# A change to a kernel

A Trainium2 kernel in raw Bass for eight cores. Each change is traced through the code before it is run; then its result is given, and at the end why.

## The inputs

From the reference program:

~~~python
D_MODEL = 1024
BATCH = 8
SEQ = 4096
DEPTH = 4
CHUNK = 64
MEM_TOKENS = 256
N_EVEN = (DEPTH + 1) // 2
N_ODD = DEPTH // 2
HGRN_HEADS = 4
HGRN_DK = 128
HGRN_DV = 128
HGRN_KEY = HGRN_HEADS * HGRN_DK
HGRN_VAL = HGRN_HEADS * HGRN_DV
SSD_HEADS = 8
SSD_HEADDIM = 64
SSD_DINNER = SSD_HEADS * SSD_HEADDIM
SSD_GROUPS = 2
SSD_STATE = 128
SSD_CONV = 4
SSD_CONV_CH = SSD_DINNER + 2 * SSD_GROUPS * SSD_STATE
AB_SPLIT_SIZES = (HGRN_KEY, HGRN_KEY, HGRN_VAL, HGRN_VAL, SSD_DINNER, SSD_CONV_CH, SSD_HEADS)
AB_IN = sum(AB_SPLIT_SIZES)
AB_OUT = HGRN_VAL + SSD_DINNER
CONF_KERNEL = 31
XATTN_HEADS = 4
XATTN_HD = D_MODEL // XATTN_HEADS
D_FF = 4 * D_MODEL
EPS = 1e-6
kernel_name = "hybrid_hgrn2_ssd_conformer_trunk"
def setup_inputs(seed: int = 0) -> dict:
    key = jax.random.key(seed)
    ks = iter(jax.random.split(key, 64))
    f32 = jnp.float32
    def nrm(shape, scale):
        return jax.random.normal(next(ks), shape, f32) * scale
    def gain(shape):
        return 1.0 + 0.02 * jax.random.normal(next(ks), shape, f32)
    D = D_MODEL
    dt0 = jnp.exp(jax.random.uniform(next(ks), (N_EVEN, SSD_HEADS), f32) * (jnp.log(0.1) - jnp.log(0.001)) + jnp.log(0.001))
    return {
        "x": nrm((BATCH, SEQ, D), 1.0),
        "mem": nrm((BATCH, MEM_TOKENS, D), 1.0),
        "mem_norm_w": gain((D,)),
        "norm_mix_w": gain((DEPTH, D)),
        "ab_w_in": nrm((N_EVEN, D, AB_IN), D ** -0.5),
        "hgrn_lb_logits": nrm((N_EVEN, HGRN_KEY), 0.5),
        "hgrn_out_norm_w": gain((N_EVEN, HGRN_VAL)),
        "ssd_conv_w": nrm((N_EVEN, SSD_CONV, SSD_CONV_CH), SSD_CONV ** -0.5),
        "ssd_conv_b": nrm((N_EVEN, SSD_CONV_CH), 0.02),
        "ssd_dt_bias": dt0 + jnp.log(-jnp.expm1(-dt0)),
        "ssd_a_log": jnp.log(jax.random.uniform(next(ks), (N_EVEN, SSD_HEADS), f32, 1.0, 16.0)),
        "ssd_d": gain((N_EVEN, SSD_HEADS)),
        "ssd_norm_w": gain((N_EVEN, SSD_DINNER)),
        "ab_w_out": nrm((N_EVEN, AB_OUT, D), AB_OUT ** -0.5),
        "cv_w_pw1": nrm((N_ODD, D, 2 * D), D ** -0.5),
        "cv_b_pw1": nrm((N_ODD, 2 * D), 0.02),
        "cv_w_dw": nrm((N_ODD, CONF_KERNEL, D), CONF_KERNEL ** -0.5),
        "cv_b_dw": nrm((N_ODD, D), 0.02),
        "cv_ln_w": gain((N_ODD, D)),
        "cv_ln_b": nrm((N_ODD, D), 0.02),
        "cv_w_pw2": nrm((N_ODD, D, D), D ** -0.5),
        "cv_b_pw2": nrm((N_ODD, D), 0.02),
        "norm_xattn_w": gain((DEPTH, D)),
        "xattn_wq": nrm((DEPTH, D, D), D ** -0.5),
        "xattn_wk": nrm((DEPTH, D, D), D ** -0.5),
        "xattn_wv": nrm((DEPTH, D, D), D ** -0.5),
        "xattn_wo": nrm((DEPTH, D, D), D ** -0.5),
        "norm_mlp_w": gain((DEPTH, D)),
        "mlp_w1": nrm((DEPTH, D, D_FF), D ** -0.5),
        "mlp_w2": nrm((DEPTH, D_FF, D), D_FF ** -0.5),
        "final_norm_w": gain((D,)),
    }
~~~

## The kernel

This version passes the check below. Parts that the changes do not touch are left out, as marked.

~~~python
import numpy as np
import concourse.bass as bass
import concourse.mybir as mybir
from concourse.bass_utils import run_bass_kernel_spmd
F32 = mybir.dt.float32
BF16 = mybir.dt.bfloat16
ALU = mybir.AluOpType
AF = mybir.ActivationFunctionType
ENGS = ("pe", "act", "dve", "pool", "sp")
D = 1024
T = 4096
TB = 512
NST = T // TB
KC = 8
MEM = 256
DFF = 4096
EPS = 1e-6
AB_IN = 3592
NTA, NTC, NQT, NRW, NYD, NSET, NSZ = 2, 1, 1, 2, 2, 2, 1
NXB, NVT, NPT, NMB = 1, 1, 1, 1
NBIAS, NAC = 100.0, 1
CBIAS = 0.0
VRK = "y"
RESERVE = 3
PRIO, PSC = 0, 29
UH = 30
UW = UH + T
RW = TB + 28
class Op:
    __slots__ = ("eng", "idx", "fn", "deps", "dma_waits", "signal", "val", "dma_sem")
    def __init__(self, eng, idx, fn):
        self.eng = eng
        self.idx = idx
        self.fn = fn
        self.deps = {}
        self.dma_waits = {}
        self.signal = False
        self.val = 0
        self.dma_sem = None
class VBank:
    def __init__(self, prog, key, kind):
        self.prog, self.key, self.kind = prog, key, kind
        self.phys = None
        prog.vbs[key] = self
    @property
    def ap(self):
        return self.prog.banks[0 if self.phys is None else self.phys]
    def __getitem__(self, i):
        return self.ap[i]
    def rearrange(self, *a, **k):
        return self.ap.rearrange(*a, **k)
class Prog:
# ... lines 53 to 83 left out
    def _bufname(k):
        return k[0] if isinstance(k, tuple) else k
    def _record(self, op, tok, reads, writes, after=()):
# ... lines 87 to 89 left out
        def add(t):
            if t is None:
                return
            if t[0] == "c":
# ... lines 94 to 157 left out
    DEF_W = {"pe": 256, "act": 384, "dve": 384, "pool": 512, "sp": 0}
    def op(self, eng, fn, reads=(), writes=(), w=None):
        writes = list(writes) + [k for k in reads if k in self.vbs and k not in writes]
        self.pending.append(("c", eng, None, fn, tuple(reads), tuple(writes), w, False, self._after(writes), self.bias))
        if self.read_hook is not None:
            self.read_hook(reads)
    def dma(self, eng, semname, fn, reads=(), writes=(), w=None, is_out=False, n=1):
        self.pending.append(("d", eng, (semname, n), fn, tuple(reads), tuple(writes), w, is_out, self._after(writes), self.bias))
    def vbank(self, kind):
        self.nvb += 1
        return VBank(self, ("vb", self.nvb), (self.stage, kind))
    def _after(self, writes):
        out = set()
        for k in writes:
            nm = self._bufname(k)
            if nm in self.olds and k not in self.begun:
                self.begun.add(k)
                out |= self.olds[nm]
        return out
    class _Fake:
        def __init__(self):
            self.call = None
        def __getattr__(self, name):
            def f(*a, **k):
                self.call = (name, a, k)
                return self
            return f
    @staticmethod
    def _fsize(ap):
        n = 1
        for d in ap.shape[1:]:
            n *= d
        return n
    ACT_CLS = None
    def _probe(self, fn):
        fk = Prog._Fake()
        fn(fk)
        return fk.call
    @staticmethod
    def _act_class(call):
        if call[0] != "activation":
            return None
        f = call[2].get("func")
        if f in (AF.Exp, AF.Ln):
            return "E"
        if f in (AF.Silu, AF.Tanh):
            return "U"
        if f == AF.Sigmoid:
            return "S"
        return None
# ... lines 208 to 231 left out
        sb = all(not x.tensor.name.startswith("ps") for x in srcs)
# ... lines 233 to 247 left out
    def _dense(aps):
        return all(x.ap[-1][0] == 1 for x in aps)
# ... lines 250 to 269 left out
    LAT = 0.2
    DMA_FIXED = 1.9
    DMA_RATE = 300e3
# ... lines 273 to 328 left out
        def lat(i):
            return self.DMA_FIXED + durs[i][1] / self.DMA_RATE if recs[i][0] == "d" else durs[i][1]
# ... lines 331 to 361 left out
        def bank_for(i):
            kd = self.vbs[head[i]].kind
            if not bank_free or turn[kd][-1] != i:
                return None
            if held[kd] > 0:
                reserve = sum(1 for x, c in kind_left.items() if x != kd and x[0] <= kd[0] and c > 0 and held[x] == 0)
                if len(bank_free) - min(reserve, RESERVE) < 1:
                    return None
            return min(bank_free, key=lambda x: (bank_free[x], x))
# ... lines 371 to 463 left out
    def _op_now(self, eng, fn, reads=(), writes=(), after=()):
        o = Op(eng, len(self.ops[eng]), fn)
        self.ops[eng].append(o)
        tok = ("c", eng, o.idx)
        self._record(o, tok, reads, writes, after)
        return tok
    def _dma_now(self, eng, semname, fn, reads=(), writes=(), after=()):
        semname, count = semname
        if semname not in self.dma_sems:
            self.dma_sems[semname] = [self.nc.alloc_semaphore("d_" + semname), 0]
# ... lines 474 to 482 left out
    def final_wait(self, eng, toks):
        self.flush()
        o = Op(eng, len(self.ops[eng]), None)
        self.ops[eng].append(o)
        for t in toks:
            if t[0] == "c":
                if o.deps.get(t[1], -1) < t[2]:
                    o.deps[t[1]] = t[2]
                    self.ops[t[1]][t[2]].signal = True
            else:
                if o.dma_waits.get(t[1], 0) < t[2]:
                    o.dma_waits[t[1]] = t[2]
    def emit(self):
        nc = self.nc
        for e in ENGS:
            if self.ops[e]:
                self.esem[e] = nc.alloc_semaphore("e_" + e)
# ... lines 500 to 534 left out
    def __init__(self, nc, P, base, size):
        self.nc, self.P = nc, P
        self.base, self.size = base, size
        self.live = []
        self.freed = []
        self.uid = 0
        self.peak_top = 0
    def alloc(self, name, shape, dtype):
        self.uid += 1
        nm = f"{name}_{self.uid}"
        esz = 4 if dtype == F32 else 2
        n = 1
        for s in shape[1:]:
            n *= s
        nbytes = (n * esz + 63) // 64 * 64
        off = 0
        for _, lo, ln in sorted(self.live, key=lambda x: x[1]):
            if lo - off >= nbytes:
                break
            off = max(off, lo + ln)
        assert off + nbytes <= self.size, f"SBUF arena overflow: {name} {off + nbytes} {self.size}"
        h = self.nc.alloc_sbuf_tensor_at(nm, list(shape), dtype, offset=self.base + off)
        olds = {x for x, lo, ln in self.freed if lo < off + nbytes and off < lo + ln}
        if olds:
            self.P.olds[nm] = olds
        self.live.append((nm, off, nbytes))
        self.peak_top = max(self.peak_top, sum(x[2] for x in self.live))
        return nm, h.ap()
    def mark(self):
        return [x[0] for x in self.live]
    def free(self, names):
        names = set(names)
        self.freed += [x for x in self.live if x[0] in names]
        self.live = [x for x in self.live if x[0] not in names]
    def release(self, mark, keep=()):
        keep = set(mark) | set(keep)
        self.free([x[0] for x in self.live if x[0] not in keep])
def _cols(v):
    v = np.asarray(v, np.float32)
    return np.ascontiguousarray(v.reshape(-1, 128).T)
def _rep(v):
    v = np.asarray(v, np.float32).reshape(1, -1)
    return np.ascontiguousarray(np.repeat(v, 128, axis=0))
# ... lines 578 to 582 left out
    def add(name, arr):
        off[name] = (cur[0], arr.shape[1])
        cols.append(arr)
        cur[0] += arr.shape[1]
# ... lines 587 to 615 left out
    return np.ascontiguousarray(np.concatenate(cols, axis=1)), off
def struct_consts():
    p = np.arange(128)[:, None]
    j = np.arange(128)[None, :]
    ident = (p == j).astype(np.float32)
    tri = (p <= j).astype(np.float32)
    scanmask = np.ones((128, 512), np.float32)
    scanmask[:, ::64] = 0.0
    ones = np.ones((128, 128), np.float32)
    id32 = (p % 32 == np.arange(32)[None, :]).astype(np.float32)
    pmask = ((p <= j) & (p // 64 == j // 64)).astype(np.float32)
    arr = np.concatenate([ident, tri, scanmask, ones, id32, pmask], axis=1)
    off = {"ident": (0, 128), "tri": (128, 128), "scanmask": (256, 512), "ones": (768, 128), "id32": (896, 32), "pmask": (928, 128)}
    return np.ascontiguousarray(arr), off
WEIGHT_NAMES = ["ab_w_in", "ab_w_out", "cv_w_pw1", "cv_w_pw2", "xattn_wq", "xattn_wk", "xattn_wv",
                "xattn_wo", "mlp_w1", "mlp_w2"]
WEIGHT_SHAPES = {"ab_w_in": [2, 1024, 3592], "ab_w_out": [2, 1024, 1024], "cv_w_pw1": [2, 1024, 2048],
# ... lines 633 to 635 left out
class Builder:
    def __init__(self, nc, coff, soff, ncc, nsc):
        self.nc = nc
        self.P = Prog(nc)
        P = self.P
        self.coff, self.soff = coff, soff
        self.xT = nc.dram_tensor("xT", [D, T], F32, kind="ExternalInput").ap()
        self.memT = nc.dram_tensor("memT", [D, MEM], F32, kind="ExternalInput").ap()
        self.cst_d = nc.dram_tensor("consts", [128, ncc], F32, kind="ExternalInput").ap()
        self.sct_d = nc.dram_tensor("sconsts", [128, nsc], F32, kind="ExternalInput").ap()
        self.W = {n: nc.dram_tensor(n, WEIGHT_SHAPES[n], F32, kind="ExternalInput").ap() for n in WEIGHT_NAMES}
        self.yT = nc.dram_tensor("yT", [D, T], F32, kind="ExternalOutput").ap()
        self.ud = nc.dram_tensor("uconv", [D, UW], BF16, kind="Internal").ap()
        self.scr = [nc.dram_tensor(f"scr{i}", [D, T], F32, kind="Internal").ap() for i in range(2)]
        total = nc.sbuf_bytes_remaining
        nsm = coff["_nsmall"][0]
        self.cst = nc.alloc_sbuf_tensor("cst", [128, nsm], F32).ap()
        self.sct = nc.alloc_sbuf_tensor("sct", [128, nsc], F32).ap()
        self.ones_bf = nc.alloc_sbuf_tensor("ones_bf", [128, 128], BF16).ap()
        self.ident_bf = nc.alloc_sbuf_tensor("ident_bf", [128, 128], BF16).ap()
        self.dv = nc.alloc_sbuf_tensor("derived", [128, 64], F32).ap()
        probe = nc.alloc_sbuf_tensor("arena_probe", [128, 16], F32)
        self.arena_base = nc.lookup_mloc(probe).addr + 64
        self.A = Arena(nc, P, self.arena_base, nc.SBUF_PARTITION_SIZE_BYTES - self.arena_base)
        self.banks = [nc.alloc_psum_tensor(f"ps{i}", [128, 512], F32).ap() for i in range(8)]
        P.banks = self.banks
# ... lines 662 to 666 left out
        P.read_hook = self._on_reads
# ... lines 668 to 671 left out
        P.op("dve", lambda e: e.tensor_copy(out=self.ident_bf, in_=self.S("ident")), reads=["sct"], writes=["ident_bf"])
    def C(self, name, lo=0, n=None):
        o, w = self.coff[name]
        if n is None:
            n = w - lo
        return self.cst[:, o + lo:o + lo + n]
    def S(self, name):
        o, w = self.soff[name]
        return self.sct[:, o:o + w]
    def bank(self):
        i = self.bank_i
        self.bank_i = (i + 1) % 5
        return ("ps", i), self.banks[i]
    def _on_reads(self, reads):
        for k in reads:
            if k in self.busy:
                self.busy[k] -= 1
                if self.busy[k] <= 0:
                    del self.busy[k]
    def gbank(self, n_reads=1):
        for d in range(8):
            i = (self.g_i + d) % 8
            if ("ps", i) not in self.busy:
                self.g_i = (i + 1) % 8
                self.busy[("ps", i)] = n_reads
                return ("ps", i), self.banks[i]
        raise RuntimeError("no free PSUM bank")
    def load_w(self, name, wd, kchunks, ncols, colblk=512, c0=0, defer=False):
        nm, w = self.A.alloc(name, [128, kchunks, ncols], BF16)
        src = wd.rearrange("(k p) n -> p k n", p=128)
        nblk = (ncols + colblk - 1) // colblk
        nk = (kchunks + 7) // 8
        def keys(col_lo, col_hi, k=None):
            bl = range(col_lo // colblk, (col_hi - 1) // colblk + 1)
            if k is None:
                return [(nm, b, kk) for b in bl for kk in range(nk)]
            return [(nm, b, k // 8) for b in bl]
        def issue():
            self._issue_w(nm, w, src, kchunks, ncols, colblk, c0, nblk)
        if defer:
            return w, keys, issue
        issue()
        return w, keys
    def _issue_w(self, nm, w, src, kchunks, ncols, colblk, c0, nblk):
        for b in range(nblk):
            lo = b * colblk
            hi = min(ncols, lo + colblk)
            kstep = max(1, min(kchunks, 8))
            for k0 in range(0, kchunks, kstep):
                self.wsem = (self.wsem + 1) % 8
                self.P.dma("pool", f"w{self.wsem}",
                           lambda e, lo=lo, hi=hi, k0=k0, kstep=kstep: e.dma_start(
                               out=w[:, k0:k0 + kstep, lo:hi], in_=src[:, k0:k0 + kstep, c0 + lo:c0 + hi]),
                           writes=[(nm, b, k0 // kstep)])
    def rms_rstd(self, x, xkey, n, sq, sqn, rstd, rstdn, ncols=TB, bankfn=None):
        P = self.P
        kb, ps = bankfn(1)
        P.bias = NBIAS
        for c in range(n):
            j = c % 2
            P.op("act", lambda e, c=c, j=j: e.activation(out=sq[:, j, 0:ncols], in_=x[:, c, 0:ncols], func=AF.Square),
                 reads=[xkey(c) if callable(xkey) else xkey], writes=[(sqn, j)])
            P.op("pe", lambda e, c=c, j=j: e.matmul(ps[:, 0:ncols], self.ones_bf, sq[:, j, 0:ncols], start=(c == 0), stop=(c == n - 1)),
                 reads=[(sqn, j), "ones_bf"], writes=[kb])
        P.op("act", lambda e: e.activation(out=rstd[:, 0:ncols], in_=ps[:, 0:ncols], func=AF.Ln, scale=1.0 / (n * 128), bias=EPS),
             reads=[kb], writes=[rstdn])
        P.op("act", lambda e: e.activation(out=rstd[:, 0:ncols], in_=rstd[:, 0:ncols], func=AF.Exp, scale=-0.5),
             reads=[rstdn], writes=[rstdn])
        P.bias = 0.0
    def make_h(self, x, xkey, gain, rstd, rstdn, hT, hTn, ncols=TB):
        self.P.bias = NBIAS
        for c in range(KC):
            self.P.op("dve", lambda e, c=c: e.scalar_tensor_tensor(
                out=hT[:, c, 0:ncols], in0=x[:, c, 0:ncols], scalar=gain[:, c:c + 1], in1=rstd[:, 0:ncols],
                op0=ALU.mult, op1=ALU.mult), reads=[xkey, rstdn, "cst"], writes=[(hTn, c)])
        self.P.bias = 0.0
    def proj(self, ps, kb, w, wkeys, col, hT, hTn, ncols=TB, m=128):
        for k in range(KC):
            self.P.op("pe", lambda e, k=k: e.matmul(ps[0:m, 0:ncols], w[:, k, col:col + m], hT[:, k, 0:ncols],
                                                     start=(k == 0), stop=(k == KC - 1)),
                      reads=wkeys(col, col + m) + [(hTn, k)], writes=[kb])
    def vproj(self, kind, w, wkeys, col, hT, hTn, ncols=TB):
        vb = self.P.vbank(kind)
        self.P.op("pe", lambda e: [e.matmul(vb[:, 0:ncols], w(k, col), hT[:, k, 0:ncols], start=(k == 0), stop=(k == KC - 1))
                                   for k in range(KC)],
                  reads=wkeys(col, col + 128) + [(hTn, k) for k in range(KC)], writes=[vb.key], w=8 * ncols)
        return vb
    def xstore(self, st, c, buf, bufname, sem):
        d = self.dst[c * 128:(c + 1) * 128, st * TB:(st + 1) * TB]
        self.P.dma("sp", sem, lambda e: e.dma_start(out=d, in_=buf), reads=[bufname], writes=[("dr", self.dst_id, st, c)],
                   is_out=(self.dst_id == "y"))
    def begin_stage(self, src, src_id, dst, dst_id):
        self.src, self.src_id, self.dst, self.dst_id = src, src_id, dst, dst_id
        self.mark = self.A.mark()
        self.P.stage += 1
    def end_stage(self):
        self.A.release(self.mark)
    def xload_keys(self, st):
        return [("dr", self.src_id, st, c) for c in range(KC)]
    def stage_mlp(self, l, src, src_id, dst, dst_id, fin=None):
        P, A = self.P, self.A
# ... lines 773 to 778 left out
        xn, xin = A.alloc("xin", [128, KC, TB], F32)
        sqn, sq = A.alloc("sq", [128, 2, TB], BF16)
        rn, rstd = A.alloc("rstd", [128, TB], F32)
        hn, hT = A.alloc("hT", [128, KC, TB], BF16)
        tn, tmp = A.alloc("tmp", [128, 2, TB], BF16)
        w2, k2 = self.load_w("w2", self.W["mlp_w2"][l], 32, D, colblk=1024)
        hidn, hid = A.alloc("hid", [128, 32, TB], BF16)
        xrn, xr = A.alloc("xr", [128, 2, TB], F32)
        if fin is not None:
            fsn, fsq = A.alloc("fsq", [128, 2, TB], BF16)
            frn, frstd = A.alloc("frstd", [128, TB], F32)
            fgain = self.C("g_fin")
        gain = self.C(f"g_mlp{l}")
        srcv = src.rearrange("(c p) t -> p c t", p=128)
        xri = 0
        def ld(st):
            P.dma("sp", "xin0", lambda e, st=st: e.dma_start(out=xin, in_=srcv[:, :, st * TB:(st + 1) * TB]),
                  reads=self.xload_keys(st), writes=[xn])
        ld(0)
        for st in range(NST):
            vr = P.vbank("r")
            self.rms_rstd(xin, xn, KC, sq, sqn, rstd, rn, bankfn=lambda n: (vr.key, vr))
            self.make_h(xin, xn, gain, rstd, rn, hT, hn)
            if st + 1 < NST:
                ld(st + 1)
            for f in range(32):
                ps = self.vproj("h", lambda k, c: w1[:, c // 512, k, c % 512:c % 512 + 128], lambda lo, hi: [(w1n, lo // 512)], f * 128, hT, hn)
                j = f % 2
                P.op("act", lambda e, ps=ps, j=j: e.activation(out=tmp[:, j, :], in_=ps[:, :], func=AF.Relu),
                     reads=[ps.key], writes=[(tn, j)])
                P.op("dve", lambda e, f=f, j=j: e.tensor_tensor(out=hid[:, f, :], in0=tmp[:, j, :], in1=tmp[:, j, :], op=ALU.mult),
                     reads=[(tn, j)], writes=[(hidn, f)])
            if fin is not None:
                vf = P.vbank("f")
            for o in range(KC):
                ps = P.vbank("o")
                for f0 in range(0, 32, 8):
                    P.op("pe", lambda e, f0=f0, o=o, ps=ps: [e.matmul(ps[:, :], w2[:, f, o * 128:(o + 1) * 128], hid[:, f, :],
# ... lines 817 to 820 left out
                P.dma("sp", f"xrl{j}", lambda e, st=st, o=o, j=j: e.dma_start(
                    out=xr[:, j, :], in_=src[o * 128:(o + 1) * 128, st * TB:(st + 1) * TB]),
                    reads=[("dr", src_id, st, o)], writes=[(xrn, j)])
                P.op("dve", lambda e, ps=ps, j=j: e.tensor_tensor(out=xr[:, j, :], in0=ps[:, :], in1=xr[:, j, :], op=ALU.add),
                     reads=[ps.key, (xrn, j)], writes=[(xrn, j)])
                self.xstore(st, o, xr[:, j, :], (xrn, j), f"xrs{j}")
                if fin is not None:
                    P.op("act", lambda e, j=j, o=o: e.activation(out=fsq[:, o % 2, :], in_=xr[:, j, :], func=AF.Square),
                         reads=[(xrn, j)], writes=[(fsn, o % 2)])
                    P.op("pe", lambda e, o=o, vf=vf: e.matmul(vf[:, :], self.ones_bf, fsq[:, o % 2, :], start=(o == 0), stop=(o == KC - 1)),
                         reads=[(fsn, o % 2), "ones_bf"], writes=[vf.key])
            if fin is not None:
                P.op("act", lambda e, vf=vf: e.activation(out=frstd, in_=vf[:, :], func=AF.Ln, scale=1.0 / D, bias=EPS),
                     reads=[vf.key], writes=[frn])
                P.op("act", lambda e: e.activation(out=frstd, in_=frstd, func=AF.Exp, scale=-0.5), reads=[frn], writes=[frn])
                for o in range(KC):
                    j = xri % 2
                    xri += 1
                    P.dma("sp", f"xrl{j}", lambda e, st=st, o=o, j=j: e.dma_start(
                        out=xr[:, j, :], in_=dst[o * 128:(o + 1) * 128, st * TB:(st + 1) * TB]),
                        reads=[("dr", dst_id, st, o)], writes=[(xrn, j)])
                    P.op("dve", lambda e, o=o, j=j: e.scalar_tensor_tensor(
                        out=xr[:, j, :], in0=xr[:, j, :], scalar=fgain[:, o:o + 1], in1=frstd, op0=ALU.mult, op1=ALU.mult),
                        reads=[(xrn, j), frn, "cst"], writes=[(xrn, j)])
                    P.dma("sp", f"xrs{j}", lambda e, st=st, o=o, j=j: e.dma_start(
                        out=fin[o * 128:(o + 1) * 128, st * TB:(st + 1) * TB], in_=xr[:, j, :]),
                        reads=[(xrn, j)], writes=[("dr", "y", st, o)], is_out=True)
        self.end_stage()
    def stage_xattn(self, l, src, src_id, dst, dst_id):
        P, A = self.P, self.A
        self.begin_stage(src, src_id, dst, dst_id)
        wq, kq = self.load_w("wq", self.W["xattn_wq"][l], 8, D)
        wk, kk = self.load_w("wk", self.W["xattn_wk"][l], 8, D)
        wv, kv = self.load_w("wv", self.W["xattn_wv"][l], 8, D)
        mn_, mem = A.alloc("mem", [128, KC, MEM], F32)
        mnn, mnT = A.alloc("mnT", [128, KC, MEM], BF16)
        sqn, sq = A.alloc("sq", [128, 2, TB], BF16)
        rn, rstd = A.alloc("rstd", [128, TB], F32)
        xin2 = [A.alloc(f"xin{i}", [128, KC, TB], F32) for i in range(1)]
        sqn_, sq_ = A.alloc("sqx", [128, 2, TB], BF16)
        rn_, rstd_ = A.alloc("rstdx", [128, TB], F32)
        hn, hT = A.alloc("hT", [128, KC, TB], BF16)
        wo, ko = self.load_w("wo", self.W["xattn_wo"][l], 8, D)
        xin2.append(A.alloc("xin1", [128, KC, TB], F32))
        ktn, KT = A.alloc("KT", [128, KC, MEM], BF16)
        vn, V = A.alloc("V", [128, 2, D], BF16)
        qT2 = [A.alloc(f"qT{i}", [128, KC, TB], BF16) for i in range(2)]
        en, E = A.alloc("E", [128, 4, 2, TB], BF16)
        rdn, rden4 = A.alloc("rden", [128, 4, TB], F32)
        on, oT = A.alloc("oT", [128, KC, TB], BF16)
        xrn, xr = A.alloc("xr", [128, 3, TB], F32)
        gain = self.C(f"g_xat{l}")
        srcv = src.rearrange("(c p) t -> p c t", p=128)
        def bk(kind):
            vb = P.vbank(kind)
            return vb.key, vb
        def ld(st):
            b = st % 2
            P.dma("sp", f"xin{b}", lambda e: e.dma_start(out=xin2[b][1], in_=srcv[:, :, st * TB:(st + 1) * TB]),
                  reads=self.xload_keys(st), writes=[xin2[b][0]])
        def queries(st):
            b = st % 2
            xn, xb = xin2[b]
            qn, qT = qT2[b]
            self.rms_rstd(xb, xn, KC, sq_, sqn_, rstd_, rn_, bankfn=lambda n: bk("r"))
            self.make_h(xb, xn, gain, rstd_, rn_, hT, hn)
            for n in range(KC):
                ps = self.vproj("p", lambda k, c: wq[:, k, c:c + 128], kq, n * 128, hT, hn)
                kb = ps.key
                P.op("act", lambda e, n=n, ps=ps, qT=qT: e.activation(out=qT[:, n, :], in_=ps[:, :], func=AF.Copy, scale=1.0 / 16.0),
                     reads=[kb], writes=[(qn, n)])
        def keys_values():
            for n in range(KC):
                ps = self.vproj("s", lambda k, c: wk[:, k, c:c + 128], kk, n * 128, mnT, mnn, ncols=MEM)
                kb = ps.key
                P.op("act", lambda e, n=n, ps=ps: e.activation(out=KT[:, n, :], in_=ps[:, 0:MEM], func=AF.Copy),
                     reads=[kb], writes=[(ktn, n)])
            for nb in range(2):
                for mt in range(2):
                    kb, ps = bk("v")
                    P.op("pe", lambda e, mt=mt, nb=nb, ps=ps: [e.matmul(
                        ps[:, :], mnT[:, k, mt * 128:(mt + 1) * 128], wv[:, k, nb * 512:(nb + 1) * 512],
                        start=(k == 0), stop=(k == KC - 1)) for k in range(KC)],
                        reads=kv(nb * 512, (nb + 1) * 512) + [(mnn, k) for k in range(KC)], writes=[kb], w=8 * 512)
                    P.op("act", lambda e, mt=mt, nb=nb, ps=ps: e.activation(out=V[:, mt, nb * 512:(nb + 1) * 512], in_=ps[:, :], func=AF.Copy),
                         reads=[kb], writes=[(vn, mt, nb)])
        P.dma("sp", "memx", lambda e: e.dma_start(out=mem, in_=self.memT.rearrange("(c p) t -> p c t", p=128)), writes=[mn_])
        ld(0)
        self.rms_rstd(mem, mn_, KC, sq, sqn, rstd, rn, ncols=MEM, bankfn=lambda n: bk("o"))
        self.make_h(mem, mn_, self.C("g_mem"), rstd, rn, mnT, mnn, ncols=MEM)
        queries(0)
        keys_values()
        xri = 0
        for st in range(NST):
            b = st % 2
            if st + 1 < NST:
                ld(st + 1)
            xn, xb = xin2[b]
            qn, qT = qT2[b]
            if st > 0:
                queries(st)
            for hd in range(4):
                eb = hd
                rden = rden4[:, hd]
                for mt in range(2):
                    kb, ps = bk("s")
                    for dc in range(2):
                        c = 2 * hd + dc
                        P.op("pe", lambda e, c=c, mt=mt, dc=dc, ps=ps, qT=qT: e.matmul(
                            ps[:, :], KT[:, c, mt * 128:(mt + 1) * 128], qT[:, c, :], start=(dc == 0), stop=(dc == 1)),
                            reads=[(ktn, c), (qn, c)], writes=[kb])
                    P.op("act", lambda e, eb=eb, mt=mt, ps=ps: e.activation(out=E[:, eb, mt, :], in_=ps[:, :], func=AF.Exp),
                         reads=[kb], writes=[(en, eb, mt)])
                kb, ps = bk("v")
                for mt in range(2):
                    P.op("pe", lambda e, eb=eb, mt=mt, ps=ps: e.matmul(ps[:, :], self.ones_bf, E[:, eb, mt, :], start=(mt == 0), stop=(mt == 1)),
                         reads=[(en, eb, mt), "ones_bf"], writes=[kb])
                P.op("act", lambda e, ps=ps, rden=rden: e.activation(out=rden, in_=ps[:, :], func=AF.Ln), reads=[kb], writes=[(rdn, hd)])
                P.op("act", lambda e, rden=rden: e.activation(out=rden, in_=rden, func=AF.Exp, scale=-1.0), reads=[(rdn, hd)], writes=[(rdn, hd)])
                for dc in range(2):
                    c = 2 * hd + dc
                    kb, ps = bk("v")
                    for mt in range(2):
                        P.op("pe", lambda e, c=c, mt=mt, eb=eb, ps=ps: e.matmul(
                            ps[:, :], V[:, mt, c * 128:(c + 1) * 128], E[:, eb, mt, :], start=(mt == 0), stop=(mt == 1)),
                            reads=[(vn, mt, c // 4), (en, eb, mt)], writes=[kb])
                    P.op("dve", lambda e, c=c, ps=ps, rden=rden: e.tensor_tensor(out=oT[:, c, :], in0=ps[:, :], in1=rden, op=ALU.mult),
                         reads=[kb, (rdn, hd)], writes=[(on, c)])
            for o in range(KC):
                ps = self.vproj("o", lambda k, c: wo[:, k, c:c + 128], ko, o * 128, oT, on)
                kb = ps.key
                j = xri % 3
                xri += 1
                P.op("dve", lambda e, ps=ps, j=j, o=o, xb=xb: e.tensor_tensor(out=xr[:, j, :], in0=ps[:, :], in1=xb[:, o, :], op=ALU.add),
                     reads=[kb, xn], writes=[(xrn, j)])
                self.xstore(st, o, xr[:, j, :], (xrn, j), f"xrs{j}")
        self.end_stage()
    def stage_conf(self, l, src, src_id, dst, dst_id):
        P, A = self.P, self.A
        o_ = l // 2
        self.begin_stage(src, src_id, dst, dst_id)
        w1, k1 = self.load_w("pw1", self.W["cv_w_pw1"][o_], 8, 2 * D)
        w2, k2 = self.load_w("pw2", self.W["cv_w_pw2"][o_], 8, D)
        xin3 = [A.alloc("xin0", [128, KC, TB], F32)]
        sqxn, sqx = A.alloc("sqx", [128, 2, TB], BF16)
        rn, rstd = A.alloc("rstd", [128, TB], F32)
        hn, hT = A.alloc("hT", [128, KC, TB], BF16)
        wdn, wdw = A.alloc("wdw", [128, KC * 32], F32)
        o_wdw = self.coff[f"wdw{o_}"][0]
# ... lines 970 to 976 left out
        zn, zpad = A.alloc("zpad", [128, KC, 32], BF16)
        sqn, sq = A.alloc("sq", [128, 2, TB], BF16)
        NU = 4
        un, ub = A.alloc("ubuf", [128, NU, TB], BF16)
        NR = 3
        Rn, R = A.alloc("taprows", [128, NR, 4, RW], BF16)
        sgn, sg = A.alloc("sig", [128, 2, TB], BF16)
        xin3 += [A.alloc(f"xin{i}", [128, KC, TB], F32) for i in (1, 2)]
        vb2 = [A.alloc(f"vbuf{i}", [128, KC, TB], F32) for i in range(2)]
        vsn, vs = A.alloc("vsum", [128, TB], F32)
        mnn, mean = A.alloc("mean", [128, TB], F32)
        r2n, rs2 = A.alloc("rs2", [128, TB], F32)
        sTn, sT = A.alloc("sT", [128, KC, TB], BF16)
        xrn, xr = A.alloc("xr", [128, 2, TB], F32)
        gain = self.C(f"g_mix{l}")
        bpw1 = self.C(f"bpw1{o_}")
        bdw = self.C(f"bdw{o_}")
# ... lines 994 to 1003 left out
        def ld(st):
            b = st % 3
            P.dma("sp", f"xin{b}", lambda e: e.dma_start(out=xin3[b][1], in_=srcv[:, :, st * TB:(st + 1) * TB]),
                  reads=self.xload_keys(st), writes=[xin3[b][0]])
        def tap_rows(c, st):
            r0 = c * 128
            t0 = st * TB
            out = []
            for s in range(4):
                n = RW - s // 3
                out.append((s, n, self.ud[r0:r0 + 128, t0 + s:t0 + s + n].rearrange("(g p) t -> p g t", p=32)))
            return out
        def bk(kind):
            vb = P.vbank(kind)
            return vb.key, vb
        ld(0)
        ld(1)
        gi = 0
        for st in range(NST):
            b = st % 3
            if st + 2 < NST:
                ld(st + 2)
            xn, xb = xin3[b]
            vbn, vb = vb2[st % 2]
            self.rms_rstd(xb, xn, KC, sqx, sqxn, rstd, rn, bankfn=lambda n: bk("r"))
# ... lines 1029 to 1088 left out
    def stage_mixer(self, l, src, src_id, dst, dst_id):
        P, A = self.P, self.A
        e_ = l // 2
        HB = TB // 2
        NP_ = TB // 128
        NC_ = TB // 64
# ... lines 1095 to 1103 left out
        gout()
        def win(k, lo, hi):
            for a, b, w_, _, _ in parts:
                if a <= lo and hi <= b:
                    return w_[:, k, lo - a:hi - a]
        def kin(lo, hi):
            for a, b, _, k_, _ in parts:
                if a <= lo and hi <= b:
                    return k_(lo - a, hi - a)
        gain = self.C(f"g_mix{l}")
# ... lines 1114 to 1142 left out
        xn, xin = A.alloc("xin", [128, KC, HB], F32)
        rn, rstd = A.alloc("rstd", [128, HB], F32)
        sqn, sq = A.alloc("sq", [128, 2, TB], BF16)
# ... lines 1146 to 1157 left out
        xrn, xr = A.alloc("xr", [128, 2, TB], F32)
        vtok2 = [A.alloc(f"vtok{i}", [128, NP_, 512], BF16) for i in range(NVT)]
        TSA = [[A.alloc(f"a{i}s{s_}", [128, TB], F32) for i in range(3)] for s_ in range(NTA)]
        TSC = [[A.alloc(f"c{i}s{s_}", [128, TB], F32) for i in range(2)] for s_ in range(NTC)]
        qt2 = [A.alloc(f"qt{i}", [128, 4, TB], BF16) for i in range(NQT)]
        ktn, kt = A.alloc("kt", [128, 2, TB], BF16)
# ... lines 1164 to 1193 left out
        def ring(name, n):
            i = cnt.get(name, 0)
            cnt[name] = i + 1
            return i % n
        def proj(col, hT, hn, kind, w=win, kw=kin):
            return self.vproj(kind, lambda k, c: w(k, c, c + 128), kw, col, hT, hn)
        def norm_in(st):
# ... lines 1201 to 1214 left out
        def hgrn_values(st):
            hn, hT = hT2[st % 2]
            vtn, vtok = vtok2[st % NVT]
            for p in range(NP_):
                vb = P.vbank("p")
                P.op("pe", lambda e, p=p, vb=vb: [e.matmul(vb[:, :], hT[:, k, p * 128:(p + 1) * 128], win(k, 1024, 1536),
                                                           start=(k == 0), stop=(k == KC - 1)) for k in range(KC)],
                     reads=kin(1024, 1536) + [(hn, k) for k in range(KC)], writes=[vb.key], w=8 * 512)
                P.op("act", lambda e, p=p, vb=vb: e.activation(out=vtok[:, p, :], in_=vb[:, :], func=AF.Copy), reads=[vb.key], writes=[(vtn, p)])
# ... lines 1224 to 1336 left out
        def ssd_dt(st):
            hn, hT = hT2[st % 2]
            D_ = dts[:, st % 2]
# ... lines 1340 to 1363 left out
        def ssd_chunk(st, q):
# ... lines 1365 to 1367 left out
            S_ = sets[gq % NSET]
# ... lines 1369 to 1375 left out
            D_ = dts[:, st % 2]
# ... lines 1377 to 1458 left out
        def project_out(st):
            for o in range(KC):
                vb = proj(o * 128, yT, yn_, "g", lambda k, lo, hi: wout[:, k, lo:hi], kout)
                j = ring("xr", 2)
                P.dma("sp", f"xrl{j}", lambda e, o=o, j=j: e.dma_start(
                    out=xr[:, j, :], in_=src[o * 128:(o + 1) * 128, st * TB:(st + 1) * TB]), reads=[("dr", src_id, st, o)], writes=[(xrn, j)])
                P.op("dve", lambda e, vb=vb, j=j: e.tensor_tensor(out=xr[:, j, :], in0=vb[:, :], in1=xr[:, j, :], op=ALU.add),
                     reads=[vb.key, (xrn, j)], writes=[(xrn, j)])
                self.xstore(st, o, xr[:, j, :], (xrn, j), f"xrs{j}")
        norm_in(0)
        for st in range(NST):
# ... lines 1470 to 1485 left out
            for q in range(NP_):
                ssd_chunk(st, q)
                P.bias = CBIAS
                hgrn_C(st, q)
                P.bias = 0.0
            project_out(st)
        self.end_stage()
def kind_is_final(stg):
    return stg[0] == "final"
def build_program(stages, ncc, nsc, coff, soff):
    nc = bass.Bass("TRN2", target_bir_lowering=False)
    B = Builder(nc, coff, soff, ncc, nsc)
    bufs = {"x": B.xT, "y": B.yT, "s0": B.scr[0], "s1": B.scr[1]}
    cur = "x"
    nxt = 0
    for i, stg in enumerate(stages):
        if kind_is_final(stg):
            continue
        fused = i + 1 < len(stages) and kind_is_final(stages[i + 1])
        last = (i == len(stages) - 1)
        dst = "y" if last else f"s{nxt}"
        if not last:
            nxt = 1 - nxt
        kind = stg[0]
        if kind == "mlp":
            B.stage_mlp(stg[1], bufs[cur], cur, bufs[dst], dst, fin=B.yT if fused else None)
        elif kind == "xattn":
            B.stage_xattn(stg[1], bufs[cur], cur, bufs[dst], dst)
        elif kind == "conf":
            B.stage_conf(stg[1], bufs[cur], cur, bufs[dst], dst)
        elif kind == "mixer":
            B.stage_mixer(stg[1], bufs[cur], cur, bufs[dst], dst)
        cur = dst
    B.P.flush()
    B.P.final_wait("sp", B.P.out_tokens)
    B.P.emit()
    return nc, B
FULL_STAGES = []
for _l in range(4):
    FULL_STAGES.append(("mixer", _l) if _l % 2 == 0 else ("conf", _l))
    FULL_STAGES.append(("xattn", _l))
    FULL_STAGES.append(("mlp", _l))
FULL_STAGES.append(("final",))
def run(inputs, stages=None):
    stages = FULL_STAGES if stages is None else stages
    x = np.asarray(inputs["x"], np.float32)
    mem = np.asarray(inputs["mem"], np.float32)
    consts, coff = pack_consts(inputs)
    sconsts, soff = struct_consts()
    nc, B = build_program(stages, consts.shape[1], sconsts.shape[1], coff, soff)
    wts = {n: np.ascontiguousarray(np.asarray(inputs[n], np.float32)) for n in WEIGHT_NAMES}
    in_maps = []
    for b in range(8):
        m = {"xT": np.ascontiguousarray(x[b].T), "memT": np.ascontiguousarray(mem[b].T),
             "consts": consts, "sconsts": sconsts}
        m.update(wts)
        in_maps.append(m)
    res = run_bass_kernel_spmd(nc, in_maps, core_ids=list(range(8)))
    out = np.stack([np.ascontiguousarray(r["yT"].T) for r in res.results], axis=0)
    return out.astype(np.float32)
def kernel(**inputs):
    return run(inputs)
~~~

## The check

Each version is built for the chip and then run in the instruction-level simulator with its race detector on. The run must end, and the outputs must be finite and agree with the reference within bounds. A version can fail by a data race, a semaphore race, a deadlock, NaN or inf, wrong values, a read of memory that it has not written, or a refusal by the build. The simulator fills memory that was never written with NaN and refuses most reads of bytes that still belong to an earlier tile.

## Change 1, to the kernel above

~~~diff
--- before.py
+++ after.py
@@ -19,10 +19,10 @@
 NTA, NTC, NQT, NRW, NYD, NSET, NSZ = 2, 1, 1, 2, 2, 2, 1
 NXB, NVT, NPT, NMB = 1, 1, 1, 1
 NBIAS, NAC = 100.0, 1
-CBIAS = 0.0
+CBIAS = 100.0
 VRK = "y"
 RESERVE = 3
-PRIO, PSC = 0, 29
+PRIO, PSC = 60, 29
 UH = 30
 UW = UH + T
 RW = TB + 28
@@ -849,28 +849,36 @@
     def stage_xattn(self, l, src, src_id, dst, dst_id):
         P, A = self.P, self.A
         self.begin_stage(src, src_id, dst, dst_id)
-        wq, kq = self.load_w("wq", self.W["xattn_wq"][l], 8, D)
         wk, kk = self.load_w("wk", self.W["xattn_wk"][l], 8, D)
-        wv, kv = self.load_w("wv", self.W["xattn_wv"][l], 8, D)
+        wqT, kq = self.load_w("wqT", self.W["xattn_wq"][l], 8, D)
         mn_, mem = A.alloc("mem", [128, KC, MEM], F32)
         mnn, mnT = A.alloc("mnT", [128, KC, MEM], BF16)
         sqn, sq = A.alloc("sq", [128, 2, TB], BF16)
         rn, rstd = A.alloc("rstd", [128, TB], F32)
-        xin2 = [A.alloc(f"xin{i}", [128, KC, TB], F32) for i in range(1)]
+        wv, kv = self.load_w("wv", self.W["xattn_wv"][l], 8, D)
+        wo, ko = self.load_w("wo", self.W["xattn_wo"][l], 8, D)
+        xin2 = [A.alloc("xin0", [128, KC, TB], F32)]
         sqn_, sq_ = A.alloc("sqx", [128, 2, TB], BF16)
         rn_, rstd_ = A.alloc("rstdx", [128, TB], F32)
         hn, hT = A.alloc("hT", [128, KC, TB], BF16)
-        wo, ko = self.load_w("wo", self.W["xattn_wo"][l], 8, D)
+        ktn, KT = A.alloc("KT", [128, KC, MEM], BF16)
+        vtn, VT = A.alloc("VT", [128, KC, MEM], BF16)
+        an, QK = A.alloc("QK", [128, KC, D], BF16)
+        vwn, VW = A.alloc("VW", [128, KC, D], BF16)
         xin2.append(A.alloc("xin1", [128, KC, TB], F32))
-        ktn, KT = A.alloc("KT", [128, KC, MEM], BF16)
-        vn, V = A.alloc("V", [128, 2, D], BF16)
-        qT2 = [A.alloc(f"qT{i}", [128, KC, TB], BF16) for i in range(2)]
         en, E = A.alloc("E", [128, 4, 2, TB], BF16)
-        rdn, rden4 = A.alloc("rden", [128, 4, TB], F32)
-        on, oT = A.alloc("oT", [128, KC, TB], BF16)
+        pn_, Pm = A.alloc("Pm", [128, 4, 2, TB], BF16)
+        rdn, rden2 = A.alloc("rden", [128, 2, TB], F32)
         xrn, xr = A.alloc("xr", [128, 3, TB], F32)
         gain = self.C(f"g_xat{l}")
         srcv = src.rearrange("(c p) t -> p c t", p=128)
+        evn = [0]
+        def evict(out, vb, n, key, scale=1.0):
+            evn[0] += 1
+            if evn[0] % 2:
+                P.op("act", lambda e: e.activation(out=out, in_=vb[:, 0:n], func=AF.Copy), reads=[vb.key], writes=[key])
+            else:
+                P.op("dve", lambda e: e.tensor_copy(out=out, in_=vb[:, 0:n]), reads=[vb.key], writes=[key])
         def bk(kind):
             vb = P.vbank(kind)
             return vb.key, vb
@@ -878,81 +886,63 @@
             b = st % 2
             P.dma("sp", f"xin{b}", lambda e: e.dma_start(out=xin2[b][1], in_=srcv[:, :, st * TB:(st + 1) * TB]),
                   reads=self.xload_keys(st), writes=[xin2[b][0]])
-        def queries(st):
-            b = st % 2
-            xn, xb = xin2[b]
-            qn, qT = qT2[b]
-            self.rms_rstd(xb, xn, KC, sq_, sqn_, rstd_, rn_, bankfn=lambda n: bk("r"))
-            self.make_h(xb, xn, gain, rstd_, rn_, hT, hn)
-            for n in range(KC):
-                ps = self.vproj("p", lambda k, c: wq[:, k, c:c + 128], kq, n * 128, hT, hn)
-                kb = ps.key
-                P.op("act", lambda e, n=n, ps=ps, qT=qT: e.activation(out=qT[:, n, :], in_=ps[:, :], func=AF.Copy, scale=1.0 / 16.0),
-                     reads=[kb], writes=[(qn, n)])
-        def keys_values():
-            for n in range(KC):
-                ps = self.vproj("s", lambda k, c: wk[:, k, c:c + 128], kk, n * 128, mnT, mnn, ncols=MEM)
-                kb = ps.key
-                P.op("act", lambda e, n=n, ps=ps: e.activation(out=KT[:, n, :], in_=ps[:, 0:MEM], func=AF.Copy),
-                     reads=[kb], writes=[(ktn, n)])
-            for nb in range(2):
-                for mt in range(2):
-                    kb, ps = bk("v")
-                    P.op("pe", lambda e, mt=mt, nb=nb, ps=ps: [e.matmul(
-                        ps[:, :], mnT[:, k, mt * 128:(mt + 1) * 128], wv[:, k, nb * 512:(nb + 1) * 512],
-                        start=(k == 0), stop=(k == KC - 1)) for k in range(KC)],
-                        reads=kv(nb * 512, (nb + 1) * 512) + [(mnn, k) for k in range(KC)], writes=[kb], w=8 * 512)
-                    P.op("act", lambda e, mt=mt, nb=nb, ps=ps: e.activation(out=V[:, mt, nb * 512:(nb + 1) * 512], in_=ps[:, :], func=AF.Copy),
-                         reads=[kb], writes=[(vn, mt, nb)])
         P.dma("sp", "memx", lambda e: e.dma_start(out=mem, in_=self.memT.rearrange("(c p) t -> p c t", p=128)), writes=[mn_])
         ld(0)
-        self.rms_rstd(mem, mn_, KC, sq, sqn, rstd, rn, ncols=MEM, bankfn=lambda n: bk("o"))
+        self.rms_rstd(mem, mn_, KC, sq, sqn, rstd, rn, ncols=MEM, bankfn=lambda n: bk("s"))
         self.make_h(mem, mn_, self.C("g_mem"), rstd, rn, mnT, mnn, ncols=MEM)
-        queries(0)
-        keys_values()
+        for w, kw, T_, tn in ((wk, kk, KT, ktn), (wv, kv, VT, vtn)):
+            for n in range(KC):
+                vb = self.vproj("s", lambda k, c, w=w: w[:, k, c:c + 128], kw, n * 128, mnT, mnn, ncols=MEM)
+                evict(T_[:, n, :], vb, MEM, (tn, n))
+            if w is wk:
+                for k in range(KC):
+                    for hp in range(2):
+                        vb = P.vbank("s")
+                        P.op("pe", lambda e, k=k, hp=hp, vb=vb: [
+                            e.matmul(vb[:, i * MEM:(i + 1) * MEM], wqT[:, 4 * hp + 2 * i + j, k * 128:(k + 1) * 128], KT[:, 4 * hp + 2 * i + j, :],
+                                     start=(j == 0), stop=(j == 1)) for i in range(2) for j in range(2)],
+                            reads=kq(k * 128, (k + 1) * 128) + [(ktn, 4 * hp + j) for j in range(4)], writes=[vb.key], w=4 * MEM)
+                        evict(QK[:, k, hp * 512:(hp + 1) * 512], vb, 512, (an, k, hp))
+        for c in range(KC):
+            h, mt = c // 2, c % 2
+            for nb in range(2):
+                vb = P.vbank("s")
+                P.op("pe", lambda e, h=h, mt=mt, nb=nb, vb=vb: [
+                    e.matmul(vb[:, :], VT[:, 2 * h + j, mt * 128:(mt + 1) * 128], wo[:, 2 * h + j, nb * 512:(nb + 1) * 512],
+                             start=(j == 0), stop=(j == 1)) for j in range(2)],
+                    reads=ko(nb * 512, (nb + 1) * 512) + [(vtn, 2 * h), (vtn, 2 * h + 1)], writes=[vb.key], w=2 * 512)
+                evict(VW[:, c, nb * 512:(nb + 1) * 512], vb, 512, (vwn, c, nb))
         xri = 0
         for st in range(NST):
             b = st % 2
             if st + 1 < NST:
                 ld(st + 1)
             xn, xb = xin2[b]
-            qn, qT = qT2[b]
-            if st > 0:
-                queries(st)
+            self.rms_rstd(xb, xn, KC, sq_, sqn_, rstd_, rn_, bankfn=lambda n: bk("r"))
+            self.make_h(xb, xn, gain, rstd_, rn_, hT, hn)
             for hd in range(4):
-                eb = hd
-                rden = rden4[:, hd]
+                rden = rden2[:, hd % 2]
+                rk = (rdn, hd % 2)
                 for mt in range(2):
-                    kb, ps = bk("s")
-                    for dc in range(2):
-                        c = 2 * hd + dc
-                        P.op("pe", lambda e, c=c, mt=mt, dc=dc, ps=ps, qT=qT: e.matmul(
-                            ps[:, :], KT[:, c, mt * 128:(mt + 1) * 128], qT[:, c, :], start=(dc == 0), stop=(dc == 1)),
-                            reads=[(ktn, c), (qn, c)], writes=[kb])
-                    P.op("act", lambda e, eb=eb, mt=mt, ps=ps: e.activation(out=E[:, eb, mt, :], in_=ps[:, :], func=AF.Exp),
-                         reads=[kb], writes=[(en, eb, mt)])
-                kb, ps = bk("v")
+                    vb = self.vproj("p", lambda k, c: QK[:, k, c:c + 128], lambda lo, hi: [(an, k, lo // 512) for k in range(KC)],
+                                    hd * 256 + mt * 128, hT, hn)
+                    P.op("act", lambda e, hd=hd, mt=mt, vb=vb: e.activation(out=E[:, hd, mt, :], in_=vb[:, :], func=AF.Exp, scale=1.0 / 16.0),
+                         reads=[vb.key], writes=[(en, hd, mt)])
+                vb = P.vbank("v")
+                P.op("pe", lambda e, hd=hd, vb=vb: [e.matmul(vb[:, :], self.ones_bf, E[:, hd, mt, :], start=(mt == 0), stop=(mt == 1)) for mt in range(2)],
+                     reads=[(en, hd, 0), (en, hd, 1), "ones_bf"], writes=[vb.key], w=2 * TB)
+                P.op("act", lambda e, vb=vb, rden=rden: e.activation(out=rden, in_=vb[:, :], func=AF.Ln), reads=[vb.key], writes=[rk])
+                P.op("act", lambda e, rden=rden: e.activation(out=rden, in_=rden, func=AF.Exp, scale=-1.0), reads=[rk], writes=[rk])
                 for mt in range(2):
-                    P.op("pe", lambda e, eb=eb, mt=mt, ps=ps: e.matmul(ps[:, :], self.ones_bf, E[:, eb, mt, :], start=(mt == 0), stop=(mt == 1)),
-                         reads=[(en, eb, mt), "ones_bf"], writes=[kb])
-                P.op("act", lambda e, ps=ps, rden=rden: e.activation(out=rden, in_=ps[:, :], func=AF.Ln), reads=[kb], writes=[(rdn, hd)])
-                P.op("act", lambda e, rden=rden: e.activation(out=rden, in_=rden, func=AF.Exp, scale=-1.0), reads=[(rdn, hd)], writes=[(rdn, hd)])
-                for dc in range(2):
-                    c = 2 * hd + dc
-                    kb, ps = bk("v")
-                    for mt in range(2):
-                        P.op("pe", lambda e, c=c, mt=mt, eb=eb, ps=ps: e.matmul(
-                            ps[:, :], V[:, mt, c * 128:(c + 1) * 128], E[:, eb, mt, :], start=(mt == 0), stop=(mt == 1)),
-                            reads=[(vn, mt, c // 4), (en, eb, mt)], writes=[kb])
-                    P.op("dve", lambda e, c=c, ps=ps, rden=rden: e.tensor_tensor(out=oT[:, c, :], in0=ps[:, :], in1=rden, op=ALU.mult),
-                         reads=[kb, (rdn, hd)], writes=[(on, c)])
+                    P.op("dve", lambda e, hd=hd, mt=mt, rden=rden: e.tensor_tensor(out=Pm[:, hd, mt, :], in0=E[:, hd, mt, :], in1=rden, op=ALU.mult),
+                         reads=[(en, hd, mt), rk], writes=[(pn_, 2 * hd + mt)])
+            Pv = Pm.rearrange("p h m t -> p (h m) t")
             for o in range(KC):
-                ps = self.vproj("o", lambda k, c: wo[:, k, c:c + 128], ko, o * 128, oT, on)
-                kb = ps.key
+                vb = self.vproj("o", lambda k, c: VW[:, k, c:c + 128], lambda lo, hi: [(vwn, k, lo // 512) for k in range(KC)], o * 128, Pv, pn_)
                 j = xri % 3
                 xri += 1
-                P.op("dve", lambda e, ps=ps, j=j, o=o, xb=xb: e.tensor_tensor(out=xr[:, j, :], in0=ps[:, :], in1=xb[:, o, :], op=ALU.add),
-                     reads=[kb, xn], writes=[(xrn, j)])
+                P.op("dve", lambda e, vb=vb, j=j, o=o, xb=xb: e.tensor_tensor(out=xr[:, j, :], in0=vb[:, :], in1=xb[:, o, :], op=ALU.add),
+                     reads=[vb.key, xn], writes=[(xrn, j)])
                 self.xstore(st, o, xr[:, j, :], (xrn, j), f"xrs{j}")
         self.end_stage()
     def stage_conf(self, l, src, src_id, dst, dst_id):
@@ -1526,6 +1516,9 @@
     FULL_STAGES.append(("xattn", _l))
     FULL_STAGES.append(("mlp", _l))
 FULL_STAGES.append(("final",))
+def extra_inputs(inputs):
+    wq = np.asarray(inputs["xattn_wq"], np.float32)
+    return {"xattn_wq": np.ascontiguousarray(wq.transpose(0, 2, 1))}
 def run(inputs, stages=None):
     stages = FULL_STAGES if stages is None else stages
     x = np.asarray(inputs["x"], np.float32)
@@ -1534,6 +1527,7 @@
     sconsts, soff = struct_consts()
     nc, B = build_program(stages, consts.shape[1], sconsts.shape[1], coff, soff)
     wts = {n: np.ascontiguousarray(np.asarray(inputs[n], np.float32)) for n in WEIGHT_NAMES}
+    wts.update(extra_inputs(inputs))
     in_maps = []
     for b in range(8):
         m = {"xT": np.ascontiguousarray(x[b].T), "memT": np.ascontiguousarray(mem[b].T),
~~~

### Trace

1. The diff, hunk by hunk.
 - Constants: `CBIAS` goes from 0.0 to 100.0 and `PRIO` from 0 to 60. Both look like inputs to the ordering of recorded ops.
 - `stage_xattn` allocations: `wq` becomes `wqT`, and `wv` and `wo` move. `VT`, `QK`, `VW` and `Pm` are new. `V`, `qT2`, `rden4` and `oT` go. `rden2` has two slots. `evict` alternates ACT and DVE.
 - `stage_xattn` body: `queries` and `keys_values` go. A prologue fills KT, QK, VT and VW through banks of kind "s". The loop uses kinds "r", "p", "v" and "o".
 - Host: `extra_inputs` transposes the last two axes of `xattn_wq`, and `run` merges it into `wts`.

2. Priority constants. The line `P.bias = CBIAS` before `hgrn_C(st, q)` puts that number into each pending record. Could a higher bias break a dependency? `op` stores reads, writes and `_after(writes)` beside the bias, and `_op_now` calls `_record(o, tok, reads, writes, after)`, which adds the waits. The use of PRIO, and parts of `flush`, are left out. The printed lines show a weight and no removed edge.

3. Space in the xattn stage, in bytes per partition. Four weights take 65536, mem 8192, mnT 4096, sq 2048, rstd 2048, xin0 16384, sqx 2048, rstdx 2048 and hT 8192, which makes 110592. KT and VT add 8192 (118784), QK and VW 32768 (151552), xin1 16384 (167936), E and Pm 16384 (184320), rden2 4096 (188416) and xr 6144 (194560). The old sum was 182272. Does 194560 fit? The unchanged fused MLP uses w1 65536, w2 65536, xin 16384, sq 2048, rstd 2048, hT 8192, tmp 2048, hid 32768, xr 4096, fsq 2048 and frstd 2048, or 202752, in the same arena. `end_stage` releases to the mark, so the stage starts from the same floor. It fits with at least 8192 bytes to spare.

4. Reused bytes. QK lies at offset 118784, over bytes of an earlier stage. `alloc` puts overlapping freed names into `P.olds[nm]`, and `_after` attaches them at the first write of each key. The keys `(an, k, hp)`, `(vwn, c, nb)`, `(vtn, n)` and `(pn_, 2 * hd + mt)` all carry the allocated name first, so `_bufname` finds it.

5. The QK product. After the host transpose, `wqT[p, kc, n]` holds Wq[n, kc*128+p]. For k=0, hp=0, i=0, the op multiplies chunks 0 and 1 (`4 * hp + 2 * i + j`), columns 0:128, with KT chunks 0 and 1. By the Trainium skill's page on TensorE the result is lhsT.T @ rhs, which here is [128 model rows, 256 memory tokens] of head 0. With i=1, chunks 2 and 3 give head 1 in columns 256:512. For hp=1, i=1 they are chunks 6 and 7, head 3, evicted to columns 768:1024. Column head*256+m is what `hd * 256 + mt * 128` later selects. For k=7 the rows are 896:1024.

6. Two groups in one bank. Does the second group's `start=(j == 0)` spoil the first? The order of the list is i=0 j=0, i=0 j=1, i=1 j=0, i=1 j=1. The PSUM page of the Trainium skill says a first matmul clears status bits of the bank and not data, so an unfinished group would lose its sum. Group 0 is already complete at that point, and its columns are not written again. The output is 512 fp32, exactly one bank.

7. Keys of the QK reads. The matmul names `kq(k * 128, (k + 1) * 128)`, which is block k//4 of the weight, and `(ktn, 4 * hp + j)` for j=0..3, the four chunks used. The evict writes `(an, k, hp)`. The score op reads `(an, k, lo // 512)` for all eight k: head 1, mt 1 starts at 384 and gives block 0; head 2 starts at 512 and gives block 1. Every byte read is therefore under a written key.

8. VT and VW. `VT[:, n, :]` comes from wv columns n*128 against mnT, so its partitions are the value channels of chunk n. For c=0, h=0, mt=0: VT chunks 0 and 1, columns 0:128, against wo chunks 0 and 1 give V_0 Wo_0 for memory tokens 0:128. For c=7: chunks 6 and 7, columns 128:256. Both halves nb write `(vwn, c, nb)`. The reads `ko(nb * 512, (nb + 1) * 512)` and both `vtn` chunks cover the operands. The output projection sums `VW[:, k, ...]` with `Pv[:, k]`, where k=2*head+mt. The rearrangement `(h m)` gives the same index, and `vproj` names `(pn_, k)`, as written.

9. Softmax. E is exp(score/16), where the old code scaled qT by 1/16 first. The ones matmul sums mt=0 and 1, then rden=exp(-ln(sum)). Pm=E*rden before VW equals the old division after V, because the factor depends only on token and head. The new bf16 roundings fall on QK, VW and Pm and replace those on q, V and oT, so the error is of similar size; a bound is not printed.

10. Late binding. Does any deferred lambda see a later loop value? `evict` takes `out, vb, n` as call locals, and so does `vproj`. The prologue passes `w=w`; the QK and VW lists bind k, hp, h, mt, nb and vb by default; the loop binds hd, mt, vb and rden. `QK` and `VW` are never rebound.

11. Rings. For rden2, hd=0 and hd=2 share `(rdn, 0)`. The Ln of hd 2 writes that key after the two multiplies of hd 0 read it, so a WAR is recorded. E and Pm of the next st reuse the same keys against their readers. `xin2` alternates: `ld(st + 1)` at st=1 overwrites xin0 after the residual adds of st=0 named `xn`. The last trip, st=7, issues no load.

12. Bank deadlock. `bank_for` gives banks in order per kind and keeps up to three free for other kinds. Can "p" take them all while "v" waits? The exp of head 0, st 1 must wait for the ones matmul of st 0, which needs "v". With "r", "v" and "o" unheld, "p" stops at five banks, so "v" can start; its reader Ln needs no bank. An "s" bank needs only an evict. In the mixer overlap the selection lines are partly left out, but no printed cycle appears.

13. Operand legality. DVE and ACT read PSUM fp32 and write bf16 SBUF. The DVE multiply takes two SBUF inputs, both starting at partition 0. PE reads SBUF and writes PSUM. Each is allowed. The weight DMA that casts to bf16 is still issued from `pool`, as the skill requires of casts.

14. Host. `wts.update(extra_inputs(inputs))` precedes `m.update(wts)`, so all eight cores get the transpose; the shape stays [4,1024,1024], square.

15. Weighing. No failure followed from the steps. The riskiest access is the QK read in the scores, closed by the evict key `(an, k, hp)` against `(an, k, lo // 512)`. The residue is the hidden effect of PRIO and CBIAS on scheduling. The forecast is that the version passes.

Verdict before the run: it passes the check (chance of passing: 87 in 100).

### Result

The version passed the check. It also gave the right result on a Trainium2 chip.

## Why change 1 passed

A near version read memory that it had not written, or went out of bounds:

~~~text
RuntimeError: Attempt to read data for sbuf tensor wv_59_101 (id: 70) accessed memory that's potentially conflicting with
  - winc_3_45 (line 556, 
~~~

From that version to this one:

~~~diff
--- before.py
+++ after.py
@@ -893,5 +893,5 @@
         for w, kw, T_, tn in ((wk, kk, KT, ktn), (wv, kv, VT, vtn)):
             for n in range(KC):
-                vb = self.vproj("s", lambda k, c: w[:, k, c:c + 128], kw, n * 128, mnT, mnn, ncols=MEM)
+                vb = self.vproj("s", lambda k, c, w=w: w[:, k, c:c + 128], kw, n * 128, mnT, mnn, ncols=MEM)
                 evict(T_[:, n, :], vb, MEM, (tn, n))
             if w is wk:
~~~

The easiest place to break was the shared prologue loop `for w, kw, T_, tn in ((wk, kk, KT, ktn), (wv, kv, VT, vtn))`. `vproj` does not call the weight function when it records an op. `P.op` appends the closure to `pending`, and `w(k, col)` is evaluated when that closure is called. The keys, `wkeys(col, col + 128)`, are evaluated at once. `lambda k, c, w=w:` freezes the tensor at the same moment as `kw`, so the K projections read `wk` under the `wk` keys and the V projections read `wv` under the `wv` keys.

The near version lacks only `w=w`. Once the loop has ended, `w` is `wv` for every such closure still pending. A K projection then reads `wv` while its recorded reads name `wk` and `mnT`, so no recorded read ties it to the DMA that fills `wv`. The message fits: a read of `wv_59_101` met bytes still belonging to `winc_3_45`, a name absent from the cross-attention allocations and likely an earlier stage's weight. The reader is likely the first K projection; the message does not name it.

The deciding rule, that a closure looks up a loop variable when called, is Python's own; that the closure is kept and called later comes from the code, and the message agrees with both. On a chip the near version was not run. By the code its KT would be built from the V weight even if the data had arrived.

The trace in hindsight. Step 10 decided it, with "The prologue passes `w=w`", though it did not follow what the missing default would cause. Step 9 is false where the new roundings "replace those on q, V and oT": V's rounding stays, since `VT` is allocated in BF16; QK, VW and Pm replace those on q and oT. Step 12 is false where an "s" bank "needs only an evict": the memory norm's bank is also of kind "s", and its reader is the Ln activation in `rms_rstd`. Steps 2 and 12 rested partly on left-out scheduler lines, and step 3 took the MLP's `w1` size from its use because its allocation is left out. The pass settles for this build that the arena fits, the schedule ends and the accuracy holds.

To carry over. When two projections are merged into one Python loop whose ops are recorded and called later, check that each closure that uses the loop's weight variable binds it, by default argument or as a call local, because the dependency keys are evaluated at record time and can name a different tensor.
